# A change to a kernel

A Trainium2 kernel in raw Bass. Each change is traced through the code before it is run; then its result is given, and at the end why.

## The inputs

From the reference program:

~~~python
D_MODEL = 2048
BATCH = 1
SEQ = 512
DEPTH = 1
DEC_BATCH = 8
DEC_SEQ = 1
PAST_LEN = 4096
PAGE_SIZE = 128
D_HG = D_MODEL // 2
D_NSA = D_MODEL - D_HG
HG_DK = 128
HG_DV = 128
HG_HEADS = D_HG // HG_DK
HG_CHUNK = 32
NSA_DH = 64
NSA_HEADS = D_NSA // NSA_DH
NSA_KV_HEADS = 4
NSA_GROUP = NSA_HEADS // NSA_KV_HEADS
KV_DIM = NSA_KV_HEADS * NSA_DH
CMP_L = 32
CMP_D = 16
CMP_R = CMP_L // CMP_D
CMP_HID = 2 * NSA_DH
SLC_L = 64
N_SEL = 16
WINDOW = 512
SLC_QBLK = 16
WIN_QBLK = 128
D_IN = 4 * D_HG + 2 * D_NSA + 6 * KV_DIM + 3 * NSA_HEADS
ALPHA = (2.0 * DEPTH) ** 0.25
BETA = (8.0 * DEPTH) ** -0.25
LN_EPS = 1e-5
RMS_EPS = 1e-6
FORCED_SCORE = 1e4
kernel_name = 'hymba_hgrn2_nsa_decode_step'
_drawn_inputs = setup_inputs
def setup_inputs(seed: int = 0) -> dict:
    key = jax.random.key(seed)
    ks = jax.random.split(key, 16)
    nrm = jax.random.normal
    f32 = jnp.float32
    n_pages = PAST_LEN // PAGE_SIZE
    n_pool = (DEC_BATCH * n_pages * 5) // 4
    win_buf = min(WINDOW, PAST_LEN)
    x_prompt = nrm(ks[0], (BATCH, SEQ, D_MODEL), f32)
    x_sample = nrm(ks[1], (DEC_BATCH, DEC_SEQ, D_MODEL), f32)
    cache_kv = nrm(ks[2], (DEPTH, n_pool, PAGE_SIZE, 4, NSA_KV_HEADS, NSA_DH), f32)
    cache_win = nrm(ks[3], (DEPTH, DEC_BATCH, win_buf, 2, NSA_KV_HEADS, NSA_DH), f32)
    state_hgrn = 0.5 * nrm(ks[4], (DEPTH, DEC_BATCH, HG_HEADS, HG_DK, HG_DV), f32)
    page_table = jax.random.permutation(ks[5], n_pool)[:DEC_BATCH * n_pages].reshape(DEC_BATCH, n_pages).astype(jnp.int32)
    w_in = nrm(ks[6], (DEPTH, D_MODEL, D_IN), f32) * D_MODEL ** -0.5
    hg_lb = nrm(ks[7], (DEPTH + 1, D_HG), f32)
    hg_norm_g = 1.0 + 0.02 * nrm(ks[8], (DEPTH, D_HG), f32)
    cmp_w1 = nrm(ks[9], (DEPTH, 2, CMP_L, NSA_DH, CMP_HID), f32) * (CMP_L * NSA_DH) ** -0.5
    cmp_w2 = nrm(ks[10], (DEPTH, 2, CMP_HID, NSA_DH), f32) * CMP_HID ** -0.5
    cmp_pe = 0.5 * nrm(ks[11], (DEPTH, 2, CMP_L, NSA_DH), f32)
    w_out = nrm(ks[12], (DEPTH, D_MODEL, D_MODEL), f32) * (BETA * D_MODEL ** -0.5)
    ln_g = 1.0 + 0.02 * nrm(ks[13], (DEPTH, D_MODEL), f32)
    ln_b = 0.02 * nrm(ks[14], (DEPTH, D_MODEL), f32)
    return {'x_prompt': x_prompt, 'x_sample': x_sample, 'cache_kv': cache_kv, 'cache_win': cache_win,
            'state_hgrn': state_hgrn, 'page_table': page_table, 'w_in': w_in, 'hg_lb': hg_lb,
            'hg_norm_g': hg_norm_g, 'cmp_w1': cmp_w1, 'cmp_w2': cmp_w2, 'cmp_pe': cmp_pe,
            'w_out': w_out, 'ln_g': ln_g, 'ln_b': ln_b}
def setup_inputs(seed=0):
    import zlib
    import numpy as np
    out = dict(_drawn_inputs(seed))
    spreads = {}
    factors = {'cache_kv': 7.487, 'hg_norm_g': 8.0, 'ln_g': 2.755, 'ln_b': 2.788}
    for name, (base, spread) in spreads.items():
        noise = np.random.default_rng([zlib.crc32(name.encode()), seed]).standard_normal(out[name].shape)
        drawn = base * np.exp(spread * noise) if base else spread * noise
        out[name] = jnp.asarray(drawn.astype(out[name].dtype))
    for name, factor in factors.items():
        out[name] = (out[name] * factor).astype(out[name].dtype)
    return out
~~~

## The kernel

This version passes the check below. Parts that the changes do not touch are left out, as marked.

~~~python
from contextlib import ExitStack
import numpy as np
import concourse.bass as bass
from concourse import mybir
F32 = mybir.dt.float32
I32 = mybir.dt.int32
U32 = mybir.dt.uint32
ALU = mybir.AluOpType
ACT = mybir.ActivationFunctionType
AX_X = mybir.AxisListType.X
P = 128
D = 2048
# ... lines 13 to 19 left out
KVH, G, DH = 4, 4, 64
CL, CD = 32, 16
SL = 64
NSEL = 16
# ... lines 24 to 98 left out
    def sem(name):
        made.append(nc.alloc_semaphore(prefix + name))
        return made[-1]
    ctx.callback(release)
    return sem
class Leads:
    def __init__(self, *sems):
        self.sems = sems
    def give(self, eng):
        for s in self.sems:
            eng.sem_inc(s, 1)
    def after(self, eng, s, n):
        eng.wait_ge(s, n + any(s is x for x in self.sems))
def hgrn_phase(nc, io, keep):
# ... lines 113 to 115 left out
    with ExitStack() as ctx:
        sb = lambda name, shape, dt=F32: ctx.enter_context(nc.sbuf_tensor(name, shape, dt))
        ps = lambda name, shape: ctx.enter_context(nc.psum_tensor(name, shape, F32))
        sem = _semaphores(nc, ctx)
# ... lines 120 to 125 left out
        hp = sb("hp", [P, 4])
# ... lines 127 to 139 left out
        pj = [ps(f"pj{n}", [P, 2, 512]) for n in range(2)]
        lev = ps("lev", [P, NLEV, P])
        pO = ps("pO", [P, 512])
        pM = ps("pM", [P, NQT, P])
# ... lines 144 to 161 left out
        after = leads.after
# ... lines 163 to 219 left out
        def _(pe):
            def project(h, j, first, end):
                b = j % 2
                entry = isinstance(h, int) and h == 0 and j == 0
                if first == 0:
# ... lines 225 to 228 left out
                for k in range(first, end):
# ... lines 230 to 238 left out
            def turn_values(h):
# ... lines 240 to 245 left out
                nc.tensor.transpose(pO[0:NB, 0:P], hi[:, SEQ:T], ident).then_inc(s_t, 1)
# ... lines 247 to 269 left out
            def outputs(h):
                after(pe, s_e, h + 1)
                for c in range(NQT):
                    cols = slice(c * P, (c + 1) * P)
                    after(pe, at, 4 * h + c + 1)
                    nc.tensor.matmul(pO[:, cols], Vn[:, c, :], AT[:, c, :], start=True, stop=(c == 0))
                    if c:
                        after(pe, st, 4 * h + c)
                        after(pe, qa_r, h + 1)
                        nc.tensor.matmul(pO[:, cols], St[:, c - 1, :], qA[:, cols], start=False, stop=True)
# ... lines 280 to 332 left out
        def _(act):
            def empty(h, j, free=None):
# ... lines 335 to 337 left out
                nc.scalar.activation(raw[j][:].rearrange("p (a t) -> p a t", a=2), pj[j % 2][:, :, 0:TH],
                                     ACT.Copy).then_inc(evac, 1)
            def keep_strip(j):
                after(act, proj, 4 * HG + j + 1)
                nc.scalar.activation(keep["old"][:, j].rearrange("p (a t) -> p a t", a=2), pj[j % 2][:, :, 0:TH],
                                     ACT.Copy).then_inc(evac, 1)
            def first(h):
# ... lines 345 to 359 left out
            def values(h):
                after(act, v_t, h + 1)
                nc.scalar.activation(Vn[:], pM[:], ACT.Copy).then_inc(v_e, 1)
# ... lines 363 to 369 left out
            def decayed(h):
                after(act, kd_t, h + 1)
                nc.scalar.activation(kdn[:], pM[:], ACT.Copy).then_inc(kd_e, 1)
# ... lines 373 to 384 left out
            with act.Fori(0, HG - 1) as i:
                first(i)
# ... lines 387 to 396 left out
            first(h)
# ... lines 398 to 407 left out
        def _(v):
# ... lines 409 to 457 left out
            def decode_states(h):
                after(v, s_t, h + 1)
                nc.vector.tensor_copy(vrow[:], pO[0:NB, 0:P]).then_inc(s_e, 1)
# ... lines 461 to 485 left out
            def finish(h):
# ... lines 487 to 489 left out
                nc.vector.tensor_copy(osb[:, 0:SEQ], pO[:]).then_inc(o_c, 1)
# ... lines 491 to 510 left out
class Chain:
    def __init__(self, eng, sem, i, n, plain=None):
        self.eng, self.sem, self.start, self.n, self.k, self.plain = eng, sem, i * n, n, 0, plain
    def __call__(self, instruction, before_plain=False):
        instruction.then_inc(self.sem, 1)
        self.k += 1
        self.eng.wait_ge(self.sem, self.start + self.k)
        if before_plain:
            self.plain(self.eng)
    def end(self):
        assert self.k == self.n, self.k
def need(eng, sem, n):
    if n > 0:
        eng.wait_ge(sem, n)
def middle_phase(nc, io, keep):
# ... lines 526 to 551 left out
    with ExitStack() as ctx:
        sb = lambda name, shape, dt=F32: ctx.enter_context(nc.sbuf_tensor(name, shape, dt))
        ps = lambda name, shape: ctx.enter_context(nc.psum_tensor(name, shape, F32))
        sem = _semaphores(nc, ctx, "m_")
# ... lines 556 to 578 left out
        pj = ps("mpj", [P, 2, 512])
        pS = [ps(f"mpS{n}", [P, 2, 512]) for n in range(2)]
        pT, pO = ps("mpT", [P, 512]), ps("mpO", [P, 512])
# ... lines 582 to 606 left out
        def bank(s):
            return pS[0] if s < HEAD and s % 2 else pj
# ... lines 609 to 622 left out
        def _(sp):
# ... lines 624 to 626 left out
            def load(s):
                need(sp, proj, s - 1)
# ... lines 629 to 646 left out
        def _(pe):
            def project(s, a, b):
                if a == 0:
                    need(pe, w_in[s % 2], 16 * (s // 2 - 2))
                    need(pe, evac, before(s) + 1)
# ... lines 652 to 659 left out
            def page_rows():
                pe.wait_ge(pag_w, 1)
                nc.tensor.transpose(pS[1][:, 1, 400:400 + 2 * NB], pagw.rearrange("p g s -> p (g s)"),
                                    ident[0:2 * NB, 0:2 * NB]).then_inc(pag_t, 1)
            def turn(s):
                pe.wait_ge(evac, s + 1)
                need(pe, copied, s - 1)
                src, out = home(s), (pT, pO)[s % 2]
                for c in range(NQT):
                    mm = nc.tensor.transpose(out[:, c * P:(c + 1) * P], src[:, c * P:(c + 1) * P], ident)
                if s < NKV:
                    need(pe, new_c, s // 4)
                    mm = nc.tensor.transpose(pS[1][0:NB, 0, (s % 4) * P:(s % 4 + 1) * P], src[:, SEQ:T], ident)
                mm.then_inc(turned, 1)
            def hidden(kind):
# ... lines 675 to 678 left out
                out = pS[1][:, 1, 0:320].rearrange("p (a h n) -> p a h n", a=2, h=KVH + 1)
# ... lines 680 to 684 left out
            def compressed():
                pe.wait_ge(hs_r, 2)
                out = pS[1][:, 1]
# ... lines 688 to 695 left out
            def scores(U):
                i, hp, g, brs, qt = unit(U)
                if brs is None:
# ... lines 699 to 703 left out
                need(pe, p_e, U - 1)
                if brs is None:
                    for qr in range(NQT):
                        mm = nc.tensor.matmul(pS[U % 2][:, 0, 64 * qr:64 * qr + 64], q[i % 2][:, qr * P:(qr + 1) * P],
                                              kbd[:, hp].rearrange("p a n -> p (a n)"), start=True, stop=True)
                else:
                    n = (qt + 1) * P
                    for par in range(2):
                        rows = slice(par * DH, (par + 1) * DH)
                        mm = nc.tensor.matmul(pS[U % 2][:, par, 0:len(brs) * n], q[i % 2][rows, qt * P:(qt + 1) * P],
# ... lines 714 to 716 left out
            def turn_weights(U, par):
# ... lines 718 to 725 left out
                if par == 0:
                    need(pe, pe_v, U)
                else:
                    pe.wait_ge(pe_a, U + 1)
                if brs is None:
# ... lines 731 to 735 left out
            def values(U):
# ... lines 737 to 740 left out
                if br is None:
                    need(pe, fin, i)
                    for qr in range(NQT):
                        for par in range(2):
                            h = 2 * hp + par
                            mm = nc.tensor.matmul(pO[par * DH:(par + 1) * DH, qr * P:(qr + 1) * P],
                                                  vcm[:, qr, h * DH:(h + 1) * DH], PTc[:, par, :],
                                                  start=(qr == 0), stop=False)
                else:
                    for c in range(NQT):
                        for par in range(2):
                            a = ((2 * br + 3) * 2 + hp) * P + par * DH
                            mm = nc.tensor.matmul(pO[par * DH:(par + 1) * DH, c * P:SEQ], NV[:, c, a:a + DH],
# ... lines 754 to 786 left out
        def _(act):
            def empty(s):
# ... lines 789 to 794 left out
                nc.scalar.activation(home(s).rearrange("p (a t) -> p a t", a=2), bank(s)[:, :, 0:TH],
                                     ACT.Copy).then_inc(evac, 1)
# ... lines 797 to 802 left out
            def hidden():
                act.wait_ge(hid, 2)
                out = pS[1][:, 1, 0:320].rearrange("p (a h n) -> p a h n", a=2, h=KVH + 1)
# ... lines 806 to 808 left out
            def exps(U):
                i, hp, g, brs, qt = unit(U)
                act.wait_ge(nm_r, U + 1)
                if brs is None:
                    nc.scalar.activation(cs[:], cs[:], ACT.Exp, scale=SCALE).then_inc(p_e, 1)
                    return
                need(act, pt, 2 * (U - 2))
                out, src = spans(Pb[U % 3], brs, qt), spans(pS[U % 2], brs, qt)
                for par in range(2):
                    for r in range(len(brs)):
                        k = par * len(brs) + r
                        ins = nc.scalar.activation(out[:, par, r], src[:, par, r], ACT.Exp,
# ... lines 821 to 823 left out
            def empty_weights(U):
                i, hp, g, brs, qt = unit(U)
                act.wait_ge(pt, 2 * U + 1)
                need(act, pv, 3 * (i - 1) + (0 if brs is None else brs[-1] + 1) + 1)
                if brs is None:
                    nc.scalar.activation(PTc[:, 0, :], pT[:, 0:P], ACT.Copy).then_inc(pe_a, 1)
                else:
                    nc.scalar.activation(blocks(brs, 0, qt), pT[:, 0:len(brs) * (qt + 1) * P].rearrange(
                        "p (r c n) -> p r c n", r=len(brs), n=P), ACT.Copy).then_inc(pe_a, 1)
            def bend(i):
                act.wait_ge(evac, ng_strip(i) + 1)
                need(act, ng_r, i)
# ... lines 836 to 855 left out
        def _(pool):
# ... lines 857 to 871 left out
            def scale(U):
                i, hp, g, brs, qt = unit(U)
                pool.wait_ge(rd_r, U + 1)
                for par in range(2):
                    if brs is None:
# ... lines 877 to 899 left out
        def _(v):
# ... lines 901 to 903 left out
            def copy_rows(s):
                v.wait_ge(turned, s + 1)
                src = (pT, pO)[s % 2]
                V.tensor_copy(NV[:, :, s * P:(s + 1) * P], src[:].rearrange("p (c n) -> p c n", c=NQT)).then_inc(copied, 1)
                if s % 4 == 3:
                    V.tensor_copy(kvn[:, (s - 3) * P:(s + 1) * P], pS[1][0:NB, 0, :]).then_inc(new_c, 1)
            def hidden():
                out = pS[1][:, 1, 0:320].rearrange("p (a h n) -> p a h n", a=2, h=KVH + 1)
# ... lines 912 to 918 left out
            def compressed():
                v.wait_ge(kct, 1)
                out = pS[1][:, 1]
# ... lines 922 to 928 left out
            def top(U):
# ... lines 930 to 932 left out
                if brs is None:
                    need(v, pt, 2 * (U - NU + 1))
                    s3 = cs[:].rearrange("p a q n -> p (a q) n")[:, :, 0:PCMP]
                    V.tensor_tensor(cs[:, :, :, 0:PCMP],
                                    pS[b][:, 0, 0:256].rearrange("p (q a n) -> p a q n", q=NQT, a=2)[:, :, :, 0:PCMP],
# ... lines 938 to 945 left out
                R = len(brs)
                row = spans(pS[b], brs, qt)
# ... lines 948 to 954 left out
            def weigh(U):
# ... lines 956 to 958 left out
                if brs is None:
# ... lines 960 to 972 left out
                R = len(brs)
# ... lines 974 to 986 left out
            def empty_weights(U):
                i, hp, g, brs, qt = unit(U)
                v.wait_ge(pt, 2 * U + 2)
                need(v, pv, 3 * (i - 1) + (0 if brs is None else brs[-1] + 1) + 1)
                if brs is None:
# ... lines 992 to 998 left out
            def finish(i):
# ... lines 1000 to 1002 left out
                V.scalar_tensor_tensor(oT[:, HG + i, 0:SEQ], pO[:], 0.5, ng[i % 2][:, 0:SEQ], ALU.mult,
# ... lines 1004 to 1009 left out
            for s in range(NKV):
                copy_rows(s)
                if s == 2:
                    v.wait_ge(pag_t, 1)
                    V.tensor_scalar(pagf, pS[1][:, 1, 400:400 + 2 * NB], 2.0 * PAGE, const[:, C_SUB:C_SUB + 1],
# ... lines 1015 to 1043 left out
def decode_output_phase(nc, io, keep):
    const, oT, gS, qS, ngS = (keep[n] for n in ("const", "oT", "gS", "qS", "ngS"))
    w1, w2v, hb = (keep[n] for n in ("w1", "w2v", "hb"))
    R, RS = KVH * G, 32 + 2 * G
    NSLC = (NSEL - 1) * SL + 1
# ... lines 1049 to 1056 left out
    with ExitStack() as ctx:
        sb = lambda name, shape, dt=F32: ctx.enter_context(nc.sbuf_tensor(name, shape, dt))
        ps = lambda name, shape: ctx.enter_context(nc.psum_tensor(name, shape, F32))
        sem = _semaphores(nc, ctx, "d_")
# ... lines 1061 to 1071 left out
        pg, pn = sb("pg", [RS, NT * P]), sb("pn", [RS, 260])
        pw = pg[:, 0:WIN]
        PTc, PTg, PTw = sb("PTcd", [P, 2, R]), sb("PTg", [P, NT, R]), sb("PTw", [P, WIN // P, R])
        col = sb("col", [RS, 16])
        gP = sb("gP", [RS, 2, NB])
        acc, om = [sb(f"acc{n}", [R, KVH * DH]) for n in range(2)], sb("om", [P, KVH * DH])
        pc = om[0:RS]
        i4, i16 = sb("i4", [RS, NBLK]), sb("i16", [RS, NBLK])
        sc, sc2 = sb("sc", [KVH, NBLK]), i4[0:KVH]
        top8, idx8 = sb("top8", [KVH, NSEL]), sb("idx8", [KVH, NSEL], U32)
        idxf, base = sb("idxf", [KVH, NSEL]), sb("base", [KVH, NSEL])
        rb = sb("rb", [KVH, NB, NBLK])
        rhs = sb("rhs", [KVH, 2, KVH, NT])
# ... lines 1085 to 1094 stand in the diff
        z.append(KV[:].rearrange("p t h d -> p (t h d)")[:, 0:D])
        gb = w1[:].rearrange("p k n e -> p k (n e)")
        yq = Vg[0:NB].rearrange("p t h d -> p (t h d)").rearrange("p (q n) -> p q n", q=NQ4)
        ys = KgT[0:NB, 0, 0:512]
        flat = hs2[:].rearrange("p a h n -> p (a h n)")
        stats = flat[:, 0:5 * NC * 6].rearrange("p (t c s) -> p t c s", t=5, c=NC)
        mv = flat[:, 128:148].rearrange("p (t s) -> p t s", t=5)
        pages_in, rb_r = sem("pages_in"), sem("rb_r")
        gp, gp_r, ps_r, pw_r = sem("gp"), sem("gp_r"), sem("ps_r"), sem("pw_r")
        x_in = [[sem("x_in0a"), sem("x_in0b")], keep["x_in1"]]
# ... lines 1105 to 1111 stand in the diff
        q_r, cs, nm_c, e_c, pn_r, ptc_e, pv_c, acc_r = (
            sem(n) for n in ("q_r", "cs", "nm_c", "e_c", "pn_r", "ptc_e", "pv_c", "acc_r"))
        imp_r, imp, sc_r, rhs_r, ix, gi_r = (sem(n) for n in ("imp_r", "imp", "sc_r", "rhs_r", "ix", "gi_r"))
        ss, nm_s, e_s, sw, nm_w, e_w = (sem(n) for n in ("ss", "nm_s", "e_s", "sw", "nm_w", "e_w"))
        pts_e, ptw_e, pv_s, pv_w, om_r, c_done = (sem(n) for n in ("pts_e", "ptw_e", "pv_s", "pv_w", "om_r", "c_done"))
# ... lines 1117 to 1121 left out
        PIECES = {
            (0, 3): "second", (1, 3): "second", (2, 3): "second", (3, 3): "second",
            (0, 1): "queries", (0, 5): "scores", (0, 8): "weights", (0, 10): "turned", (0, 11): "sums",
            (0, 12): "first", (0, 13): "values", (0, 14): "slots", (0, 15): "acc", (1, 0): "bases", (1, 5): "rows",
# ... lines 1126 to 1144 left out
                g, p = (g - 1, p) if g else (3, p - 1)
                return (name, (g, p)) if 0 <= p < NB else None
            if name:
                b = p - (2 if name.isupper() else 1)
                return (name, b) if 0 <= b < NB and not (b == NB - 1 and name in LAST.values()) else None
# ... lines 1150 to 1174 stand in the diff
                    do["product"](p, g, n)
                    then = following(p, g)
                    if n < 8 and then:
                        do["turn"](*then, n)
                    it = piece(p, g, n)
                    if it and it[0] in do:
                        do[it[0]](it[1])
                do["end"](p, g)
        @block.sync
        def _(sp):
            sp.dma_start(pages, io["pages"].to_broadcast([KVH, NB * NPAGE])).then_inc(pages_in, 16)
            def window(b):
                need(sp, pv_w, b)
                need(sp, w_out, 16 * b)
# ... lines 1189 to 1194 left out
                sp.dma_start(Vg[SL:SL + 1, NT - 1].rearrange("p h d -> p (h d)"), new(768, 256)).then_inc(new_in, 16)
                sp.wait_ge(w_in, 64 * b + 64)
                sp.dma_start(io["win_sample"][b].rearrange("(p t) e -> p t e", p=P), Wt[:]).then_inc(w_out, 16)
            loads = (0, 0), (1, 1), (0, 2), (1, 3), (0, 0), (0, 1)
            def weights(i):
# ... lines 1200 to 1208 stand in the diff
            weights(0)
            window(NB - 2)
            read(NB - 1, 3)
            weights(1)
            for n in range(2):
# ... lines 1214 to 1236 left out
        def _(pool):
            pairs = cache.rearrange("g r (s d) -> (g r s) d", d=2 * KVH * DH)
            heads = cache.rearrange("g r (s d) -> (g r s) d", d=DH)
            for n in range(2):
                nc.gpsimd.memset(XT[n][:, :, :, HSUB:HSUB + 1], 0.0).then_inc(seam, 1)
            for n in range(2):
                nc.gpsimd.memset(qbd[n][:], 0.0).then_inc(init, 1)
            nc.gpsimd.memset(pn[:], 0.0).then_inc(init, 1)
# ... lines 1245 to 1253 stand in the diff
                        in_offset=bass.IndirectOffsetOnAxis(ap=row[:, 2 * b + half, r:r + 1], axis=0),
                    ).then_inc(x_in[half][part], 16)
            def chosen(b, q):
                if q == 0:
                    pool.wait_ge(gi_r, b + 1)
                if 4 * b + q:
                    pool.wait_ge(v_r, 4 * b + q)
                    pool.wait_ge(k_c, 4 * b + q)
                for t in (2 * q, 2 * q + 1):
                    n = P if t < NT - 1 else SL
                    for h in range(KVH):
                        a = h * NT + t
                        pool.indirect_dma_start(
                            out=KV[0:n, t - 2 * q, h, :], out_offset=None, in_=heads,
                            in_offset=bass.IndirectOffsetOnAxis(ap=gi[b % 2][0:n, a:a + 1], axis=0),
                        ).then_inc(g_in, 16)
            rows(0, 0, 0)
            rows(0, 0, 1)
            for p in range(NB + 1):
                for q in range(4):
                    if p + 1 < NB:
                        rows(p + 1, 1 - q // 2, q % 2)
                    if p:
                        chosen(p - 1, q)
        @block.tensor
        def _(pe):
            def free(key):
                bank, k = place[key]
                need(pe, ev[bank], emptied[key][0])
                return bank
            def turn(g, b, u):
                k, half = g % 2, half_of(g)
                a, hp, jg = u % 2, u // 2 % 2, u // 4
                if u % 4 == 0:
                    pe.wait_ge(x_in[half][jg], 128 * b + 128)
                bank = free((g, b, u))
                for j in range(4):
                    mm = nc.tensor.transpose(tb[bank][:, j * P:(j + 1) * P],
                                             X[half][:, 2 * (4 * jg + j) + a, (2 * k + hp) * P:(2 * k + hp + 1) * P],
                                             ident)
                mm.then_inc(tr[bank], 1)
            def product(p, g, n):
                if p >= NB:
                    output(4 * (p - NB) + g, n)
                    return
                if n == 0:
# ... lines 1300 to 1308 stand in the diff
                    need(pe, hs_r[g % 2], 2 * p + g // 2)
                r, jp = divmod(n, CD // 2)
                if (p, g, n) == (0, 0, CD // 2):
                    pe.wait_ge(seam, 2)
                mm = nc.tensor.matmul(pH[g % 2][:], w1[:, g % 2, n, :], XT[g % 2][:, jp, :, r:r + HSUB],
# ... lines 1314 to 1328 left out
            def output_rows(i):
                n, load = ((0, 2), (0, 3), (1, 2), (0, 4))[i]
                pe.wait_ge(wo_in[n], 16 * load)
                need(pe, yq_r, i)
                for k in range(KT):
                    q = k % NQ4
                    mm = nc.tensor.matmul(pS[32 * q:32 * q + NB, 0:512], oT[:, k, SEQ:T], wo[n][:, k, :],
                                          start=(k < NQ4), stop=(k >= KT - NQ4))
                mm.then_inc(yp_r, 1)
            def second(which):
                g, b = which
                pe.wait_ge(hs_r[g % 2], 2 * b + g // 2 + 1)
                need(pe, k2_e, 4 * b + g)
                need(pe, gi_r, b if g else b - 1)
                if g % 2 == 0:
                    for par in range(2):
                        mm = nc.tensor.matmul(pK[par * DH:(par + 1) * DH, 0:2 * HSUB], w2v[:, 0, :],
                                              hs[g % 2].rearrange("p (a b) n -> p a b n", b=2)[:, :, par, :],
                                              start=True, stop=True)
                else:
                    for h in range(KVH):
                        mm = nc.tensor.matmul(pK[:, h * DH:(h + 1) * DH], hs[g % 2][:, h, :], w2v[:, 1, :],
# ... lines 1351 to 1357 left out
            def scores(b):
                pe.wait_ge(k2_e, 4 * b + 4)
                pe.wait_ge(q_r, b + 1)
                scores_of(b, pK[:, 256:512], kcT, NCMP).then_inc(cs, 1)
            def turned(b):
                pe.wait_ge(pn_r, b + 1)
                bank = free(("turned", b))
                for nt in range(2):
                    n = min(P, NCMP - nt * P)
                    mm = nc.tensor.transpose(tb[bank][0:n, nt * 64:nt * 64 + RS], pn[:, 1 + nt * P:1 + nt * P + n],
                                             ident[0:RS, 0:RS])
                mm.then_inc(tr[bank], 1)
            def sums(b):
                pe.wait_ge(imp_r, b + 1)
                nc.tensor.matmul(pK[0:KVH, 0:NBLK], const[0:RS, C_GRP:C_GRP + KVH], i16[:],
                                 start=True, stop=True).then_inc(imp, 1)
            def values(b):
                pe.wait_ge(ptc_e, b + 1)
                pe.wait_ge(sc_r, b + 1)
                for nt in range(2):
                    n = min(P, NCMP - nt * P)
                    mm = nc.tensor.matmul(pK[0:R, 0:256], PTc[0:n, nt, :], vc[0:n, nt, :],
                                          start=(nt == 0), stop=(nt == 1))
                mm.then_inc(pv_c, 1)
            def rows(b):
# ... lines 1383 to 1385 left out
                for a in range(2):
                    mm = nc.tensor.matmul(pK[:, 256:256 + KVH * NT], const[0:KVH, C_HALF + a * P:C_HALF + (a + 1) * P],
                                          rhs[:, a].rearrange("p h t -> p (h t)"), start=(a == 0), stop=(a == 1))
                mm.then_inc(ix, 1)
            def keys(q):
                def do(b):
                    pe.wait_ge(k_c, 4 * b + q + 1)
                    bank = free((QUARTERS[q], b))
                    for hp in range(2):
                        for t in range(2):
                            n = SL if 2 * q + t == NT - 1 else P
                            j = 2 * hp + t
                            mm = nc.tensor.transpose(tb[bank][:, j * P:j * P + n],
                                                     Kc[0:n, t, 2 * hp:2 * hp + 2, :].rearrange("p h d -> p (h d)"),
                                                     ident[0:n, 0:n])
                    mm.then_inc(tr[bank], 1)
                return do
            def turned_in(key):
                bank, k = place[key]
                pe.wait_ge(ev[bank], emptied[key][1])
# ... lines 1406 to 1411 stand in the diff
            def newest(b, hp):
                if hp == 0:
                    pe.wait_ge(w_in, 64 * b + 64)
                bank = free((f"NEWEST{hp}", b))
                for j in range(4):
                    mm = nc.tensor.transpose(tb[bank][:, j * P:(j + 1) * P], Wt[:, j, hp * P:(hp + 1) * P], ident)
                mm.then_inc(tr[bank], 1)
            def newest_scores(b):
                for hp in range(2):
                    turned_in((f"NEWEST{hp}", b))
                pe.wait_ge(e_s, b + 1)
                scores_of(b, pS, KwT, WIN).then_inc(sw, 1)
            def chosen_turned(b):
                pe.wait_ge(ps_r, b + 1)
                bank = free(("TURNED", b))
                for t in range(NT):
                    n = min(P, NSLC - t * P)
                    mm = nc.tensor.transpose(tb[bank][0:n, t * 64:t * 64 + RS], pg[:, t * P:t * P + n],
                                             ident[0:RS, 0:RS])
                mm.then_inc(tr[bank], 1)
            def chosen_values(b):
# ... lines 1433 to 1435 left out
                need(pe, om_r, b)
                for t in range(NT):
                    n = min(P, NSLC - t * P)
                    q = t % 4
                    mm = nc.tensor.matmul(pO[32 * q:32 * q + R, 0:256], PTg[0:n, t, :],
                                          Vg[0:n, t].rearrange("p h d -> p (h d)"), start=(t < 4), stop=False)
                mm.then_inc(pv_s, 1)
            def newest_turned(b):
                pe.wait_ge(pw_r, b + 1)
                bank = free(("WTURNED", b))
                for t in range(WIN // P):
                    mm = nc.tensor.transpose(tb[bank][:, t * 64:t * 64 + RS], pw[:, t * P:(t + 1) * P],
                                             ident[0:RS, 0:RS])
                mm.then_inc(tr[bank], 1)
            def newest_values(b):
                pe.wait_ge(ptw_e, b + 1)
                for t in range(WIN // P):
                    mm = nc.tensor.matmul(pO[32 * t:32 * t + R, 0:256], PTw[:, t, :], Wt[:, t, 256:512],
                                          start=False, stop=True)
                mm.then_inc(pv_w, 1)
            def done(b):
                pe.wait_ge(om_r, b + 1)
                bank = free(("DONE", b))
                for hp in range(2):
                    mm = nc.tensor.matmul(tb[bank][:, hp * R:(hp + 1) * R], om[:, hp * P:(hp + 1) * P],
                                          const[:, C_FOLD:C_FOLD + R], start=True, stop=True)
                mm.then_inc(tr[bank], 1)
            for u in range(8):
                turn(0, 0, u)
            nc.tensor.matmul(pH[1][0:RS, 0:3 * NB], const[0:R, C_SEL:C_SEL + RS], gS[:].rearrange("p n b -> p (n b)"),
                             start=True, stop=True).then_inc(gp, 1)
            program(pe, {
                "product": product, "turn": turn, "end": lambda p, g: None, "second": second, "scores": scores,
                "turned": turned, "sums": sums, "values": values, "rows": rows,
                **{QUARTERS[q]: keys(q) for q in range(4)}, "SCORES": chosen_scores, "NEWEST0": lambda b: newest(b, 0),
                "NEWEST1": lambda b: newest(b, 1), "WSCORES": newest_scores, "TURNED": chosen_turned,
# ... lines 1472 to 1483 left out
        def empty(eng, g, b, u):
            par = 0 if eng is nc.vector else 1
            a, hp, jg = u % 2, u // 2 % 2, u // 4
            bank, k = place[(g, b, u)]
            copy = (lambda d, s: nc.vector.tensor_copy(d, s)) if par == 0 else (
                lambda d, s: nc.scalar.activation(d, s, ACT.Copy))
            if u == 0:
                need(eng, hid[g % 2], 2 * b + g // 2)
                if g >= 2:
                    own = XT[g % 2][:].rearrange("p j (a b) n -> p j a b n", b=2)[:, :, :, par, :]
                    copy(own[:, :, :, HSUB:HSUB + 1], own[:, :, :, 0:1]).then_inc(edge[par], 1)
                    eng.wait_ge(edge[par], 2 * b + g - 1)
            eng.wait_ge(tr[bank], k + 1)
            src = tb[bank][:].rearrange("p (j n) -> p j n", j=4)
            copy(XT[g % 2][a * DH:(a + 1) * DH, 4 * jg:4 * jg + 4, 2 * hp + par, 0:HSUB],
# ... lines 1499 to 1514 stand in the diff
                return lambda b: empty_keys(eng, (QUARTERS[q], b), KgT[:, :, a:a + m], m,
# ... lines 1516 to 1522 stand in the diff
            def end(p, g):
                if p >= NB:
                    return
                if (p, g) == (0, 0):
                    act.wait_ge(seam, 2)
                act.wait_ge(hid[g % 2], 2 * p + g // 2 + 1)
                need(act, k2_e, 4 * p + g - 1)
                A(hs[g % 2].rearrange("p a n -> p (a n)"), pH[g % 2][:], ACT.Sigmoid,
                  bias=hb[:, g % 2:g % 2 + 1]).then_inc(sgm[g % 2], 1)
            def scores(b):
                act.wait_ge(nm_c, b + 1)
                A(pc[:, 0:NCMP], pK[0:RS, 256:256 + NCMP], ACT.Exp, bias=col[:, 1:2], scale=SCALE,
                  accum_out=col[:, 2:3]).then_inc(e_c, 1)
            def chosen_scores(b):
                act.wait_ge(nm_s, b + 1)
                A(pg[:, 0:NSLC], pS[0:RS, 0:NSLC], ACT.Exp, bias=col[:, 4:5], scale=SCALE,
                  accum_out=col[:, 5:6]).then_inc(e_s, 1)
            def newest_scores(b):
                act.wait_ge(nm_w, b + 1)
                A(pw[:], pS[0:RS, 0:WIN], ACT.Exp, bias=col[:, 8:9], scale=SCALE,
                  accum_out=col[:, 9:10]).then_inc(e_w, 1)
            def fetch(q):
                def do(b):
                    act.wait_ge(g_in, 512 * b + 128 * (q + 1))
                    if 4 * b + q:
                        bank, k = place[QUARTERS[q - 1], b if q else b - 1]
                        act.wait_ge(tr[bank], k + 1)
                    A(Kc[:], KV[:, :, :, 0:DH], ACT.Copy).then_inc(k_c, 1)
                return do
            def gather(i):
                act.wait_ge(yp_r, i + 1)
                need(act, ys_r, i)
                for q in range(NQ4):
                    ins = A(yq[:, q, :], pS[32 * q:32 * q + NB, 0:512], ACT.Copy)
# ... lines 1557 to 1578 left out
        def _(v):
# ... lines 1580 to 1589 left out
            def second(which):
                g, b = which
                v.wait_ge(k2, 4 * b + g + 1)
                half = half_of(g)
                if g % 2 == 0:
                    V.tensor_copy(kcT[:, :, half * HSUB:(half + 1) * HSUB],
                                  pK[:, 0:2 * HSUB].rearrange("p (a n) -> p a n", a=2)).then_inc(k2_e, 1)
                else:
                    V.tensor_copy(vc[:, half, :], pK[:, 0:KVH * DH]).then_inc(k2_e, 1)
            def packed(t):
                return t.rearrange("p t (h r) -> p t h r", h=2)
            def picked(bank, n, t, m):
                return tb[bank][0:n, t * 64:(t + m) * 64].rearrange("p (t h r) -> p t h r", h=2, r=32)[:, :, :, 0:2 * G]
# ... lines 1603 to 1610 left out
            def scores(b):
                c = chains["b", b] = Chain(v, bchain, b, 12)
                v.wait_ge(cs, b + 1)
                c(V.tensor_reduce(col[:, 0:1], pK[0:RS, 256:256 + NCMP], AX_X, ALU.max))
# ... lines 1615 to 1625 left out
            def turned(b):
                bank, k = place["turned", b]
                v.wait_ge(tr[bank], k + 1)
# ... lines 1629 to 1631 left out
                v.sem_inc(ev[bank], 1)
            def sums(b):
                c = chains["b", b]
                v.wait_ge(imp, b + 1)
                V.tensor_copy(sc[:, 1:NBLK - 1], pK[0:KVH, 1:NBLK - 1]).then_inc(sc_r, 1)
                v.wait_ge(sc_r, b + 1)
                c(V.max(top8[:, 0:8], sc[:]))
            def first(b):
# ... lines 1640 to 1647 left out
            def weigh(b):
                v.wait_ge(pv_c, b + 1)
                V.tensor_scalar(acc[b % 2][:], pK[0:R, 0:256], gS[:, 0, b:b + 1], None, ALU.mult).then_inc(acc_r, 1)
# ... lines 1651 to 1655 left out
            def bases(b):
# ... lines 1657 to 1659 left out
                for a in range(2):
                    half = base[:].rearrange("p (t a) -> p a t", a=2)[:, a:a + 1, :]
                    ins = V.tensor_tensor(rhs[:, a], half.to_broadcast([KVH, KVH, NT]),
# ... lines 1663 to 1665 left out
            def rows(b):
# ... lines 1667 to 1669 left out
                V.tensor_tensor(gi[b % 2][:], pK[:, 256:256 + KVH * NT], const[:, C_ROW:C_ROW + KVH * NT],
                                ALU.add).then_inc(gi_r, 1)
            def fetch(q):
                def do(b):
                    v.wait_ge(g_in, 512 * b + 128 * (q + 1))
                    need(v, pv_s, b)
                    if q < 3:
                        V.tensor_copy(Vg[:, 2 * q:2 * q + 2], KV[:, :, :, RUN - DH:RUN]).then_inc(v_r, 1)
                    else:
                        V.tensor_copy(Vg[:, NT - 2], KV[:, 0, :, RUN - DH:RUN])
                        V.tensor_copy(Vg[0:SL, NT - 1], KV[0:SL, 1, :, RUN - DH:RUN]).then_inc(v_r, 1)
                        need(v, sw, b)
                        V.tensor_copy(KgT[:, :, NSLC - 1:NSLC], keep["ksS"][:, :, b:b + 1]).then_inc(kn_r, 1)
                return do
            def chosen_scores(b):
                c = chains["c", b] = Chain(v, cchain, b, 7)
                v.wait_ge(ss, b + 1)
                c(V.tensor_reduce(col[:, 3:4], pS[0:RS, 0:NSLC], AX_X, ALU.max))
                V.tensor_scalar(col[:, 4:5], col[:, 3:4], -SCALE, None, ALU.mult).then_inc(nm_s, 1)
            def newest_scores(b):
                c = chains["c", b]
                v.wait_ge(sw, b + 1)
                c(V.tensor_reduce(col[:, 7:8], pS[0:RS, 0:WIN], AX_X, ALU.max))
                V.tensor_scalar(col[:, 8:9], col[:, 7:8], -SCALE, None, ALU.mult).then_inc(nm_w, 1)
            def chosen_turned(b):
                bank, k = place["TURNED", b]
                v.wait_ge(tr[bank], k + 1)
# ... lines 1697 to 1699 left out
                v.sem_inc(ev[bank], 1)
            def newest_turned(b):
                bank, k = place["WTURNED", b]
                v.wait_ge(tr[bank], k + 1)
                V.tensor_copy(packed(PTw[:]), picked(bank, P, 0, WIN // P)).then_inc(ptw_e, 1)
                v.wait_ge(ptw_e, b + 1)
                v.sem_inc(ev[bank], 1)
            def chosen_scaled(b):
# ... lines 1708 to 1711 left out
                V.tensor_scalar(pg[:, 0:NSLC], pg[:, 0:NSLC], col[:, 5:6], None, ALU.mult).then_inc(ps_r, 1)
# ... lines 1713 to 1718 left out
            def add_up(b):
# ... lines 1720 to 1722 left out
                c(V.tensor_copy(om[:], pO[:, 0:256]))
                V.tensor_tensor(om[0:R], om[0:R], acc[b % 2][:], ALU.add).then_inc(om_r, 1)
            def done(b):
                chains["c", b].end()
                bank, k = place["DONE", b]
                v.wait_ge(tr[bank], k + 1)
                for hp in range(2):
                    for par in range(2):
                        d, a = slice(par * DH, (par + 1) * DH), hp * R + (2 * hp + par) * G
                        V.tensor_tensor(oT[d, HG + hp * G:HG + (hp + 1) * G, SEQ + b:SEQ + b + 1],
                                        tb[bank][d, a:a + G].unsqueeze(2), ngS[d, hp * G:(hp + 1) * G, b:b + 1],
                                        ALU.mult).then_inc(c_done, 1)
                v.wait_ge(c_done, 4 * b + 4)
                v.sem_inc(ev[bank], 1)
# ... lines 1737 to 1755 left out
            def norm(n, t, m):
# ... lines 1757 to 1759 left out
                V.scalar_tensor_tensor(z[t][0:m], z[t][0:m], mv[0:m, t, 0:1], gb[0:m, 0], ALU.subtract,
                                       ALU.mult).then_inc(cg_r, 1)
                v.wait_ge(cg_r, n + 1)
                v.wait_ge(rs_r, n + 1)
                V.scalar_tensor_tensor(z[t][0:m], z[t][0:m], mv[0:m, t, 3:4], gb[0:m, 1], ALU.mult,
                                       ALU.add).then_inc(z_r, 1)
            for u in range(8):
                empty(V, 0, 0, u)
            V.memset(pS[0:RS, 0:NSLC], 0.0).then_inc(init, 1)
            V.memset(pK[0:RS, 256:512], 0.0).then_inc(init, 1)
            V.memset(pO[:, 0:256], 0.0).then_inc(init, 1)
            v.wait_ge(gp, 1)
            V.tensor_copy(gP[:].rearrange("p n b -> p (n b)"), pH[1][0:RS, NB:3 * NB]).then_inc(gp_r, 1)
            v.wait_ge(gp_r, 1)
            v.wait_ge(pages_in, 16)
            r3 = rb[:].rearrange("p b (g a) -> p (b g) a", a=2)
            for a in range(2):
                ins = V.tensor_scalar(r3[:, :, a:a + 1], pages.unsqueeze(2), float(PAGE), float(SL * a),
                                      ALU.mult, ALU.add)
            ins.then_inc(rb_r, 1)
            v.wait_ge(rb_r, 1)
            v.wait_ge(seam, 2)
            v.wait_ge(init, 7)
            program(v, {
                "product": lambda p, g, n: None, "turn": lambda g, b, u: empty(V, g, b, u), "end": end,
                "second": second, "queries": queries, "scores": scores, "weights": weights, "turned": turned,
                "sums": sums, "first": first, "values": values, "acc": weigh, "slots": slots, "bases": bases,
                "rows": rows, "SCORES": chosen_scores, "WSCORES": newest_scores, "TURNED": chosen_turned,
                "WTURNED": newest_turned, "SCALE": chosen_scaled,
                "WSCALE": newest_scaled, "SUM": add_up, "DONE": done, **{FETCH[q]: fetch(q) for q in range(4)}, **key_pieces(V)})
            v.wait_ge(gb_in, 16)
# ... lines 1791 to 1848 left out
def kernel(x_prompt, x_sample, cache_kv, cache_win, state_hgrn, page_table, w_in, hg_lb, hg_norm_g,
# ... lines 1850 to 1884 left out
    arrays = {n: np.ascontiguousarray(a) for n, a in arrays.items()}
    io = {n: nc.dram_tensor("d_" + n, a.shape, mybir.dt.from_np(a.dtype), kind="ExternalInput").ap()
          for n, a in arrays.items()}
    io |= {n: nc.dram_tensor("d_" + n, s, F32, kind="ExternalOutput").ap() for n, s in outs.items()}
    io["new_rows"] = nc.dram_tensor("new_rows", (NB, 6 * KVH * DH), F32, kind="Internal").ap()
    build(nc, io)
    got = run_bass_kernel_spmd(nc, [{"d_" + n: a for n, a in arrays.items()}], core_ids=[0]).results[0]
# ... lines 1892 to 1897 left out
~~~

## The check

Each version is built for the chip and then run in the instruction-level simulator with its race detector on. The run must end, and the outputs must be finite and agree with the reference within bounds. A version can fail by a data race, a semaphore race, a deadlock, NaN or inf, wrong values, a read of memory that it has not written, or a refusal by the build. The simulator fills memory that was never written with NaN and refuses most reads of bytes that still belong to an earlier tile.

## Change 1, to the kernel above

~~~diff
--- before.py
+++ after.py
@@ -1085,10 +1085,10 @@
         gi = [sb(f"gi{n}", [P, KVH * NT], I32) for n in range(2)]
         row = keep["row"]
         pages = pg[0:KVH, 0:NB * NPAGE].bitcast(I32)
-        tb = [ps(f"dtb{n}", [P, 512]) for n in range(2)]
+        tb = [ps(f"dtb{n}", [P, 512]) for n in range(3)]
         pH = [ps(f"dpH{n}", [P, 512]) for n in range(2)]
-        pK, pO = ps("dpK", [P, 512]), ps("dpO", [P, 512])
-        pS = ps("dpS", [P, 1024])
+        pK, pS = ps("dpK", [P, 512]), ps("dpS", [P, 1024])
+        pO = pS[:, 512:1024]
         oh = pg[0:KVH].rearrange("p (s j) -> p s j", s=NSEL)
         wo = X[1], X[0]
         z = [XT[n // 2][:].rearrange("p j h n -> p (j h n)")[:, (n % 2) * D:(n % 2 + 1) * D] for n in range(NQT)]
@@ -1105,7 +1105,7 @@
         edge = [sem("edge0"), sem("edge1")]
         w_in, w_out, new_in = sem("w_in"), sem("w_out"), sem("new_in")
         g_in, v_r, k_c, kn_r = sem("g_in"), sem("v_r"), sem("k_c"), sem("kn_r")
-        tr, ev = [sem("tr0"), sem("tr1")], [sem("ev0"), sem("ev1")]
+        tr, ev = ([sem(f"{n}{b}") for b in range(3)] for n in ("tr", "ev"))
         hid, sgm, hs_r = ([sem(f"{n}{b}") for b in range(2)] for n in ("hid", "sgm", "hs"))
         k2, k2_e = sem("k2"), sem("k2_e")
         init, seam, bchain, cchain = (sem(n) for n in ("init", "seam", "bchain", "cchain"))
@@ -1150,25 +1150,30 @@
         def following(p, g):
             g, p = (g + 1, p) if g < 3 else (0, p + 1)
             return (g, p) if p < NB else None
-        place, had, counts, emptied = {}, [0, 0], [0, 0], {}
-        def put(key, bank):
+        place, had, counts, emptied = {}, [0, 0, 0], [0, 0, 0], {}
+        def put(key):
+            bank = sum(had) % 3
             n = 2 if len(key) == 3 else 1
             place[key], emptied[key] = (bank, had[bank]), (counts[bank], counts[bank] + n)
             had[bank] += 1
             counts[bank] += n
+        def turned_by(g, b):
+            return {place[(g, b, u)][0]: place[(g, b, u)][1] + 1 for u in range(8)}.items()
+        def emptied_by(g, b):
+            return {place[(g, b, u)][0]: emptied[(g, b, u)][1] for u in range(8)}.items()
         FETCH = "fetch0", "fetch1", "FETCH2", "FETCH3"
         QUARTERS = "keys0", "keys1", "KEYS2", "KEYS3"
         TURNS = ("turned", *QUARTERS, "NEWEST0", "NEWEST1", "TURNED", "WTURNED", "DONE")
         for u in range(8):
-            put((0, 0, u), u % 2)
+            put((0, 0, u))
         for p, g in PASSES:
             for n in range(NS):
                 then = following(p, g)
                 if n < 8 and then:
-                    put((*then, n), n % 2)
+                    put((*then, n))
                 it = piece(p, g, n)
                 if it and it[0] in TURNS:
-                    put(it, (n + 1) % 2 if n < 8 and then else (n // 2 + 1) % 2)
+                    put(it)
         def program(eng, do):
             for p, g in PASSES:
                 for n in range(NS):
@@ -1200,9 +1205,8 @@
                 n, c = loads[i]
                 sp.dma_start(wo[n][:], io["w_out"][c]).then_inc(wo_in[n], 16)
             def read(b, g):
-                for u in (6, 7):
-                    bank, k = place[(g, b, u)]
-                    sp.wait_ge(tr[bank], k + 1)
+                for bank, k in turned_by(g, b):
+                    sp.wait_ge(tr[bank], k)
             for b in range(NB - 2):
                 window(b)
             read(NB - 1, 1)
@@ -1245,9 +1249,8 @@
             nc.gpsimd.memset(sc[:], FORCED).then_inc(init, 1)
             def rows(b, half, part):
                 if b and part == 0:
-                    for u in (6, 7):
-                        bank, k = place[(3 - 2 * half, b - 1, u)]
-                        pool.wait_ge(tr[bank], k + 1)
+                    for bank, k in turned_by(3 - 2 * half, b - 1):
+                        pool.wait_ge(tr[bank], k)
                 for r in range(8 * part, 8 * part + 8):
                     pool.indirect_dma_start(
                         out=X[half][:, r, :], out_offset=None, in_=pairs,
@@ -1300,9 +1303,8 @@
                     if (p, g) == (0, 1):
                         pe.wait_ge(gp_r, 1)
                         pe.wait_ge(init, 7)
-                    for u in (6, 7):
-                        bank, k = place[(g, p, u)]
-                        pe.wait_ge(ev[bank], emptied[(g, p, u)][1])
+                    for bank, k in emptied_by(g, p):
+                        pe.wait_ge(ev[bank], k)
                     if g >= 2:
                         for a in range(2):
                             pe.wait_ge(edge[a], 2 * p + g - 1)
@@ -1406,6 +1408,7 @@
             def chosen_scores(b):
                 turned_in((QUARTERS[3], b))
                 pe.wait_ge(kn_r, b + 1)
+                need(pe, om_r, b)
                 need(pe, e_w, b)
                 scores_of(b, pS, KgT, 512)
                 scores_of(b, pS, KgT, NSLC - 512, 512).then_inc(ss, 1)
@@ -1499,16 +1502,14 @@
                  src[par * DH:(par + 1) * DH]).then_inc(ev[bank], 1)
         def empty_keys(eng, key, dst, m, free_of=None):
             bank, k = place[key]
-            if bank != (0 if eng is nc.vector else 1):
-                return
             eng.wait_ge(tr[bank], k + 1)
             if free_of:
                 eng.wait_ge(*free_of)
             src = tb[bank][:, 0:m] if m == WIN else tb[bank][:].rearrange("p (a n) -> p a n", a=2)[:, :, 0:m]
-            if bank == 0:
-                nc.vector.tensor_copy(dst, src).then_inc(ev[0], 1)
+            if eng is nc.vector:
+                nc.vector.tensor_copy(dst, src).then_inc(ev[bank], 1)
             else:
-                nc.scalar.activation(dst, src, ACT.Copy).then_inc(ev[1], 1)
+                nc.scalar.activation(dst, src, ACT.Copy).then_inc(ev[bank], 1)
         def key_pieces(eng):
             def chosen(q):
                 a, m = q * 2 * P, 2 * P if q < 3 else P + SL
@@ -1516,7 +1517,8 @@
                                             ((ss, sw)[q // 2], b) if b else None)
             def newest(hp):
                 return lambda b: empty_keys(eng, (f"NEWEST{hp}", b), KwT[:, hp, :], WIN, (ss, b + 1))
-            return {**{QUARTERS[q]: chosen(q) for q in range(4)}, **{f"NEWEST{hp}": newest(hp) for hp in range(2)}}
+            first, n = (0, 1) if eng is nc.vector else (2, 0)
+            return {**{QUARTERS[q]: chosen(q) for q in range(first, first + 2)}, f"NEWEST{n}": newest(n)}
         @block.scalar
         def _(act):
             A = nc.scalar.activation
~~~

### Trace

1. Diff in order.
 - PSUM: `tb` goes from 2 to 3 tensors; `pO` becomes the view `pS[:, 512:1024]`.
 - Semaphores: `tr` and `ev` become three each.
 - Planner: `put` rotates with `sum(had) % 3`; new helpers `turned_by` and `emptied_by`.
 - `read`, `rows` and `product` replace the `(6, 7)` waits with helper loops.
 - PE `chosen_scores`: adds `need(pe, om_r, b)`.
 - `empty_keys`: no longer returns by bank. `key_pieces` gives keys0, keys1 and NEWEST1 to Vector, and KEYS2, KEYS3 and NEWEST0 to Scalar.

2. PSUM space. Before: tb 2, pH 2, pK 1, pO 1, pS 2 = 8 banks. After: tb 3, pH 2, pK 1, pS 2 = 8. `pS` is [P,1024] fp32, 4 KiB, and `pO` is exactly its second bank. `pO[32 * q:32 * q + R, 0:256]` stays within one bank. It fits.

3. Rotation. The prologue puts u=0..7 in banks 0,1,2,0,1,2,0,1, each `had` at 0,0,0,1,1,1,2,2. Counts per turn are 2, so `emptied[(0,0,7)]` on bank 1 is (4,6), `emptied[(0,0,6)]` on bank 0 is (4,6), and `emptied[(0,0,5)]` on bank 2 is (2,4). `emptied_by(0,0)` yields {0:6, 1:6, 2:4}. Vector and Scalar each add 1 per turn, so bank 0 reaches 6 after u=0,3,6. The product waits for all eight turns.

4. A middle pass may insert a piece between turns, for example u=0 bank 0, u=1 bank 1, piece bank 2, u=2 bank 0. Each dict entry is overwritten by the later u, so the threshold is always that bank's last turn. A bank that no u uses needs no wait. `turned_by` stores `place[1] + 1`, and the callers wait on `k` without another +1. The arguments match: keys are `(g, b, u)`, and the calls are `(g, p)`, `(g, b)` and `(3 - 2 * half, b - 1)`.

5. Can two increments satisfy one `ev` wait out of turn? PE refills a bank only after `need(pe, ev[bank], emptied[key][0])`, the full count of all earlier users. The consumers wait `tr[bank] >= k + 1`. Increments for a later key therefore cannot fill an earlier threshold.

6. Key engine split. The piece dictionaries hold QUARTERS 0,1 and NEWEST1 for Vector, 2,3 and NEWEST0 for Scalar: each key has exactly one emptier, one increment, matching n=1 for a two-element key. Does `chosen_scores` still see all of KgT, given that it waits only `turned_in((QUARTERS[3], b))`? KEYS2 and KEYS3 both run on Scalar in that order, a strict FIFO engine whose KEYS3 increment comes after. keys0 and keys1 run on Vector before FETCH3, whose last copy raises `kn_r`, and `pe.wait_ge(kn_r, b + 1)` follows. The kernel itself takes a last instruction's increment for several on one engine, as in `ins.then_inc(rb_r, 1)`. All four quarters are covered, including the last batch, when no turns remain. `newest_scores` waits on both NEWEST keys by name.

7. Overwrites of KgT and KwT. `free_of` is unchanged: `ss` for quarters 0,1, `sw` for 2,3, `(ss, b + 1)` for NEWEST. Each is a PE completion and holds for whichever engine writes. Whether KwT shares bytes with KgT is in left-out lines; the waits do not depend on the engine.

8. Shared bank, forward direction. For batch b, `chosen_scores` writes columns 0..960, so bank 1 holds 512..960. Vector takes the max (then `nm_s`), Scalar does exp (`e_s`). Then `pg` is scaled (`ps_r`), transposed and copied to PTg, and only then `chosen_values` writes `pO`; its entry waits are left out in part, but its operand PTg is downstream of `e_s`. `newest_scores` writes only 0..511, bank 0, as do its max and exp readers. PE writing bank 1 while they read bank 0 is no collision.

9. Backward direction. `SUM` copies `pO` under a chain wait, then the add raises `om_r`. SCORES(b) now has `need(pe, om_r, b)`: b=0 none, b=1 needs 1, the last b=NB-1=7 needs 7. Every reader of `pO` for b-1 has finished. The line closes the reuse.

10. Can that wait hang? Upper-case pieces run for b = p - 2, so SUM(b-1) on Vector sits one p earlier than SCORES(b) on PE. The last batch may be moved by `LAST`, whose table is left out. SCORES already needs `e_w` of b-1, and its exp rewrites `pg`, of which `pw` is a view. No printed line shows a cycle.

11. Accumulation bits. The second `scores_of` call of SCORES goes to bank 1 before `chosen_values`, whose first four matmuls use `start=(t < 4)`, one per quadrant. `newest_values` adds with `start=False` on these same rows. Between them only bank 0 gets a start. The Trainium skill's PSUM page limits a clear to one 2 KiB bank and the written quadrants, so no partial sum is lost.

12. Stale rows. `chosen_values` writes rows 0..15 and 32..47, so pS rows 8..15, columns 512..767, can now hold attention sums rather than zeros. Max and exp over rows 0..39 read them: finite, exp at most 1. `picked` keeps only 0:2G = 8 of each 32, dropping them. In the other direction, `om` copies 128 rows; rows 0..15 of each quadrant are overwritten by start matmuls, and the remaining rows hold the zero memset.

13. Init. `V.memset(pS[0:RS, 0:NSLC])` and `V.memset(pO[:, 0:256])` now overlap on rows 0..39, columns 512..767, with no wait between. Both are Vector writes of 0.0, with a pK memset in between. Vector's queue is strict FIFO and an op does not start until the pipe empties; the skill's warning concerns read-after-write. A write-after-write of equal zeros cannot change a value. A strict detector could still object; that is the remaining exposure. PE waits `init` 7, so no other engine touches the bank meanwhile.

14. Order of emptying. Vector and Scalar follow the same `program` order as PE: turn, then piece. With key waits moving engine, NEWEST1 on Vector waits on `ss` b+1, issued by PE before NEWEST1. No inversion.

15. Weighing. No certain fault was found. The riskiest new access is SCORES(b) writing the bank that `SUM` of b-1 reads, closed by `need(pe, om_r, b)`; the quarter split is closed by `kn_r` and Scalar order. The residual risks are the overlapping memsets and the unseen `LAST` table and `output` lines. The forecast is a pass.

Verdict before the run: it passes the check (chance of passing: 77 in 100).

### Result

The version failed with a data race.

~~~text
RaceCondition: Single-core race (core 0)
WRITE(dpS) without proper synchronization with prior op WRITE(dpS) which is DVE instruction #921, but this WRITE is only synchronized with DVE instructions through #917.
Prior Instruction I-11049 : DVE Memset out=[dt.float32@dpS_set:[[1024, 40], [1, 961]]] mode=Const constant=0  update:S[d_init]++1
Current Instruction I-11051 : DVE Memset out=[dt.float32@dpS_set+512:[[1024, 128], [1, 256]]] mode=Const constant=0  update:S[d_init]++1
~~~

## Why change 1 failed

Another version passed the same check. Against the failing version:

~~~diff
--- before.py
+++ after.py
@@ -1302,7 +1302,7 @@
                 if n == 0:
                     if (p, g) == (0, 1):
                         pe.wait_ge(gp_r, 1)
-                        pe.wait_ge(init, 7)
+                        pe.wait_ge(init, 6)
                     for bank, k in emptied_by(g, p):
                         pe.wait_ge(ev[bank], k)
                     if g >= 2:
@@ -1767,9 +1767,8 @@
                                        ALU.add).then_inc(z_r, 1)
             for u in range(8):
                 empty(V, 0, 0, u)
-            V.memset(pS[0:RS, 0:NSLC], 0.0).then_inc(init, 1)
+            V.memset(pS[:, 0:NSLC], 0.0).then_inc(init, 1)
             V.memset(pK[0:RS, 256:512], 0.0).then_inc(init, 1)
-            V.memset(pO[:, 0:256], 0.0).then_inc(init, 1)
             v.wait_ge(gp, 1)
             V.tensor_copy(gP[:].rearrange("p n b -> p (n b)"), pH[1][0:RS, NB:3 * NB]).then_inc(gp_r, 1)
             v.wait_ge(gp_r, 1)
@@ -1781,7 +1780,7 @@
             ins.then_inc(rb_r, 1)
             v.wait_ge(rb_r, 1)
             v.wait_ge(seam, 2)
-            v.wait_ge(init, 7)
+            v.wait_ge(init, 6)
             program(v, {
                 "product": lambda p, g, n: None, "turn": lambda g, b, u: empty(V, g, b, u), "end": end,
                 "second": second, "queries": queries, "scores": scores, "weights": weights, "turned": turned,
~~~

The message names two Vector memsets with no wait between them. With `RS` = 32 + 2·4 = 40 and `NSLC` = 15·64 + 1 = 961, `V.memset(pS[0:RS, 0:NSLC], 0.0)` is the printed `[[1024, 40], [1, 961]]`. After `pO = pS[:, 512:1024]`, `V.memset(pO[:, 0:256], 0.0)` becomes `dpS_set+512:[[1024, 128], [1, 256]]`. They overlap on rows 0 to 39, columns 512 to 767.

Only the pK memset stands between them. The second write is therefore synchronized through #917, short of #921. The later `v.wait_ge(init, 7)` is too late. In the passing kernel the same two lines were safe because `pO` was its own tensor, `dpO`.

The repair covers both regions, and more rows besides, in one write with `V.memset(pS[:, 0:NSLC], 0.0)`, deletes the `pO` memset, and lowers both waits to 6: four Pool increments plus two Vector ones. That removes the overlap itself rather than hiding it.

The rule comes from the message: overlapping Vector writes need a wait or an explicit drain between them. The Trainium skill's VectorE page says the next op does not start until the pipe empties, adds that an op that is not held starts earlier, and shows staleness only for read-after-write; the checker is stricter. Both memsets store 0.0, so either landing order leaves the same bytes, and the first Vector and PE users wait for `init`. Only the checker objects; a chip was not run.

The trace in hindsight. Step 13 went wrong. It found the exact pair and the right overlap, then wrote "A write-after-write of equal zeros cannot change a value" and left the detector as "remaining exposure". That settled harm on a chip, whereas the check asks for ordering and does not look at values. The assumption that strict FIFO satisfies the detector was never tested. Step 13 also gave "an op does not start until the pipe empties" without the VectorE page's qualifier that an op that is not held starts earlier.

The printed code showed otherwise. Overlapping Vector steps are routinely separated by a wait: `Chain.__call__` issues `self.eng.wait_ge(self.sem, self.start + self.k)` after every instruction, and `V.tensor_copy(gP...)` is followed by `v.wait_ge(gp_r, 1)`. Between the two memsets there is none.

Step 15 then listed the overlap as residual and named SCORES as the riskiest access, although the memset overlap occurs once on every schedule. Step 14 also said "No inversion" without the piece table for those keys; the printed lines do not establish it. The bank counts of step 3 recount correctly.

To carry over. When a change turns a separate tensor into a view of another, intersect every pair of initial writes to the two names. Under this checker an overlap of two Vector writes needs a wait or an explicit drain between them, even when both store the same value.
